# A change to a kernel

A Trainium2 kernel in Tile. Each change is traced through the code before it is run; then its result is given, and at the end why.

## The inputs

From the reference program:

~~~python
D_MODEL = 1024
BATCH = 1
SEQ = 256
DEPTH = 2
W_LRU = D_MODEL // 2
LRU_BLOCKS = 8
LRU_C = 8.0
CONV_K = 4
SSM_HEAD_DIM = 64
SSM_D_INNER = D_MODEL
SSM_HEADS = SSM_D_INNER // SSM_HEAD_DIM
SSM_GROUPS = 2
SSM_STATE = 128
SSM_CHUNK = 128
SSM_CONV_CH = SSM_D_INNER + 2 * SSM_GROUPS * SSM_STATE
ATTN_HEAD_DIM = 64
ATTN_Q_HEADS = (D_MODEL // 2) // ATTN_HEAD_DIM
ATTN_KV_HEADS = 2
WINDOW = 128
ATTN_BLOCK = WINDOW
MIX_WIDTH = W_LRU + SSM_D_INNER + ATTN_Q_HEADS * ATTN_HEAD_DIM
_SEG = (W_LRU, W_LRU,
        SSM_D_INNER, SSM_CONV_CH, SSM_HEADS,
        ATTN_Q_HEADS * ATTN_HEAD_DIM,
        ATTN_KV_HEADS * ATTN_HEAD_DIM,
        ATTN_KV_HEADS * ATTN_HEAD_DIM)
IN_COLS = sum(_SEG)
SPLIT_POINTS = tuple(int(v) for v in np.cumsum(_SEG)[:-1])
PEER_HEADS = 8
PEER_NKEYS = 128
PEER_EXPERTS = PEER_NKEYS * PEER_NKEYS
PEER_DKEY = 128
PEER_TOPK = 16
PEER_CHUNK = 128
DN_ALPHA = (2 * DEPTH) ** 0.25
DN_BETA = (8 * DEPTH) ** -0.25
LN_EPS = 1e-5
~~~

The reference program's inputs, by name, type and shape:

~~~text
x: float32 [1, 256, 1024]
emb_ln_g: float32 [1024]
emb_ln_b: float32 [1024]
w_in: float32 [2, 1024, 4368]
rg_conv_w: float32 [2, 4, 512]
rg_conv_b: float32 [2, 512]
rg_wa: float32 [2, 8, 64, 64]
rg_ba: float32 [2, 512]
rg_wx: float32 [2, 8, 64, 64]
rg_bx: float32 [2, 512]
rg_lambda: float32 [2, 512]
ssm_conv_w: float32 [2, 4, 1536]
ssm_conv_b: float32 [2, 1536]
ssm_dt_bias: float32 [2, 16]
ssm_a_log: float32 [2, 16]
ssm_d: float32 [2, 16]
ssm_norm_g: float32 [2, 1024]
attn_sinks: float32 [2, 8]
w_out: float32 [2, 2048, 1024]
ln1_g: float32 [2, 1024]
ln1_b: float32 [2, 1024]
peer_wq: float32 [2, 1024, 1024]
peer_keys: float32 [2, 2, 128, 64]
peer_u: float32 [2, 16384, 1024]
peer_v: float32 [2, 16384, 1024]
ln2_g: float32 [2, 1024]
ln2_b: float32 [2, 1024]
~~~

## The kernel

This version passes the check below. Parts that the changes do not touch are left out, as marked.

~~~python
from contextlib import ExitStack
import concourse.bass as bass
import concourse.tile as tile
from concourse import mybir
from concourse._compat import with_exitstack
F32 = mybir.dt.float32
F32R = mybir.dt.float32r
BF16 = mybir.dt.bfloat16
F16 = mybir.dt.float16
U32 = mybir.dt.uint32
AF = mybir.ActivationFunctionType
OP = mybir.AluOpType
AX = mybir.AxisListType
D = 1024
SEQ = 256
DEPTH = 2
KD = D // 128
EPS = 1e-5
ALPHA = float((2 * DEPTH) ** 0.25)
NEG = -1e30
N_XBC, N_Z, N_RGX, N_RGG, N_QKV = 12, 8, 4, 4, 6
N_IN = 1 + N_XBC + N_Z + N_RGX + N_RGG + N_QKV
N_OUT = 16
N_WQ = 8
N_W = N_IN + N_OUT + N_WQ
_PP = {}
# ... lines 27 to 31 left out
PPW = _off
_RB = {"dtb": (0, 16), "alog": (16, 16), "dsk": (32, 16), "sink": (48, 8)}
RBW = 56
R_RAW = 4
LOOK = 2
HEAD = 3
GS = float(2 ** 15)
PACE = 1.4
@with_exitstack
def trunk(ctx, tc, x, wst, ut, vr, pp_d, rb_d, lnrow, bd_d, keys_d, out):
    nc = tc.nc
    PE, ACT, DVE, POOL, SP = nc.tensor, nc.scalar, nc.vector, nc.gpsimd, nc.sync
    const = ctx.enter_context(tc.tile_pool(name="const", bufs=1))
    hpool = ctx.enter_context(tc.tile_pool(name="hpool", bufs=1))
    stream = ctx.enter_context(tc.tile_pool(name="stream", bufs=1))
    psum = ctx.enter_context(tc.tile_pool(name="psum", bufs=1, space=bass.MemoryType.PSUM))
    dram = ctx.enter_context(tc.tile_pool(name="dram", bufs=1, space=bass.MemoryType.DRAM))
    items = []
    index = {}
    def item(key, ap, kind="w"):
        index[key] = len(items)
        items.append((ap, kind))
    h_dram = []
    for l in range(DEPTH):
        hd = dram.tile([2, 128, D], F32, name=f"hd{l}")
        h_dram.append(hd)
    def row(i):
        return bass.AP(tensor=lnrow.tensor, offset=lnrow.offset + i * D, ap=[[0, 128], [1, D]])
    for l in range(DEPTH):
        for i in range(N_IN + N_OUT):
            item(("w", l, i), wst[l, i])
        item(("g1", l), row(2 + 4 * l), "r")
        item(("b1", l), row(3 + 4 * l), "r")
        for i in range(N_IN + N_OUT, N_W):
            item(("w", l, i), wst[l, i])
        for j in range(128):
            item(("u", l, j), ut[l, j])
        for j in range(128):
            item(("v", l, j), vr[l, :, j])
        for tb in range(2):
            item(("h", l, tb), h_dram[l][tb], "r")
        item(("g2", l), row(4 + 4 * l), "r")
        item(("b2", l), row(5 + 4 * l), "r")
    on_pool = set()
    for l in range(DEPTH):
        on_pool.update(index["w", l, i] for i in (0, 1, 14, 16, 18, N_IN + N_OUT, N_IN + N_OUT + 1))
        on_pool.update(index["u", l, j] for j in range(2, 52) if j % 3)
    st = dict(nd=0, ns=0)
    raws, splits, done = {}, {}, set()
    def pump_dma():
        first = 0
        while st["nd"] < len(items):
            n = st["nd"]
            if n - R_RAW >= 0 and (n - R_RAW) not in done:
                return
            raw = stream.tile([128, D], F32, name="raw", bufs=R_RAW)
            SP.dma_start(out=raw, in_=items[n][0])
            raws[n] = raw
            st["nd"] += 1
    def pump_split(upto):
        while st["ns"] <= min(upto, len(items) - 1):
            n = st["ns"]
            if items[n][1] == "w":
                pump_dma()
                if n not in raws:
                    return
                raw = raws.pop(n)
                hi = stream.tile([128, D], F32R, name="hi", bufs=LOOK + 1)
                lo = stream.tile([128, D], F32R, name="lo", bufs=LOOK + 1)
                ACT.activation(hi, raw, AF.Copy)
                (POOL if n in on_pool else DVE).tensor_tensor(lo, raw, hi.bitcast(F32), op=OP.subtract)
                splits[n] = (hi, lo)
                done.add(n)
                pump_dma()
            st["ns"] += 1
    def weights(key, ahead=True):
        n = index[key]
        pump_split(n)
        if ahead:
            pump_split(n + LOOK)
        return splits.pop(n)
    def rawtile(key):
        n = index[key]
        pump_dma()
        return raws[n]
    def rawdone(key):
        n = index[key]
        raws.pop(n)
        done.add(n)
        pump_dma()
    mixp = tc.tile_pool(name="mix0", bufs=1)
    mix = mixp.__enter__()
    jp = mix.tile([128, 128], F32, name="jp")
    POOL.iota(jp, pattern=[[1, 128]], base=0, channel_multiplier=-1, allow_small_or_imprecise_dtypes=True)
    ident = const.tile([128, 128], F32, name="ident")
    POOL.tensor_scalar(ident, jp, 0.0, None, op0=OP.is_equal)
    iota2 = const.tile([128, 128, 2], F16, name="iota2")
    iota16 = const.tile([128, 16, 16], BF16, name="iota16")
    identb = const.tile([128, 128], BF16, name="identb")
    tri_le = const.tile([128, 128], F32, name="tri_le")
    tri_gt = const.tile([128, 128], F32, name="tri_gt")
    tri_gr = const.tile([128, 128], F32R, name="tri_gr")
    mask0 = const.tile([128, 4, 128], BF16, name="mask0")
    mask1 = const.tile([128, 2, 2, 128], BF16, name="mask1")
    pp = const.tile([128, DEPTH, PPW], F32, name="pp")
    rb = const.tile([128, DEPTH, RBW], F32, name="rb")
    kbd = const.tile([128, DEPTH, 128], F32, name="kbd")
    def P(name, l, i, n=1):
        o, _ = _PP[name]
        return pp[:, l, o + i:o + i + n]
    def RB(name, l):
        o, w = _RB[name]
        return rb[:, l, o:o + w]
    def make_consts():
        POOL.iota(iota2, pattern=[[1, 128], [0, 2]], base=0, channel_multiplier=0, allow_small_or_imprecise_dtypes=True)
        POOL.iota(iota16, pattern=[[1, 16], [0, 16]], base=0, channel_multiplier=0, allow_small_or_imprecise_dtypes=True)
        POOL.tensor_scalar(identb, jp, 0.0, None, op0=OP.is_equal)
        POOL.tensor_scalar(tri_le, jp, 0.0, None, op0=OP.is_ge)
        POOL.tensor_scalar(tri_gt, jp, 0.0, None, op0=OP.is_lt)
        POOL.tensor_scalar(tri_gr, jp, 0.0, None, op0=OP.is_lt)
        for i in range(4):
            POOL.tensor_scalar(mask0[:, i, :], jp, 0.0, NEG, op0=OP.is_gt, op1=OP.mult)
        for i in range(2):
            POOL.tensor_scalar(mask1[:, i, 0, :], jp, 0.0, NEG, op0=OP.is_le, op1=OP.mult)
            POOL.tensor_scalar(mask1[:, i, 1, :], jp, 0.0, NEG, op0=OP.is_gt, op1=OP.mult)
    def load_params():
        POOL.dma_start(out=pp, in_=pp_d.rearrange("l p w -> p l w"))
        POOL.dma_start(out=rb, in_=bass.AP(tensor=rb_d.tensor, offset=rb_d.offset,
                                           ap=[[0, 128], [RBW, DEPTH], [1, RBW]]))
        for i in range(2):
            SP.dma_start(out=kbd[i * 64:(i + 1) * 64, :, :], in_=keys_d[:, i].rearrange("l d k -> d l k"))
    def mm(ps, lhsT, rhs, start, stop):
        PE.matmul(ps, lhsT, rhs, start=start, stop=stop)
    def bank(shape, name="w"):
        return psum.tile(shape, F32, name="w", bufs=4)
    def acc_bank():
        return psum.tile([128, 512], F32, name="acc", bufs=4)
    def layer_norm(h, pool, pre, gb, store, nxt=None, final=False, after=None, unit=1.0):
        ring = isinstance(gb[0], tuple)
        g, b = (rawtile(k) for k in gb) if ring else gb
        with tc.high_priority():
            hT = layer_norm_(h, pool, pre, g, b, store, nxt and index[nxt], final, after, unit)
        for k in gb if ring else ():
            rawdone(k)
        return hT
    warm = const.tile([128, 2], F32, name="warm")
    def load_sqrt(src):
        ACT.activation(warm[:, 1:2], src.bitcast(F32), AF.Sqrt, scale=0.0)
    def layer_norm_(h, pool, pre, g, b, store, nxt, final, after, unit):
        hT = None
        if not final:
            hTh = hpool.tile([128, KD, SEQ], F32R, name="hTh")
            hTl = hpool.tile([128, KD, SEQ], F32R, name="hTl")
            hT = (hTh, hTl)
        xg = pool.tile([128, 2, D], F32, name="sz")
        sq = pool.tile([128, 2, D], F32, name="xdt")
        sm = pool.tile([128, 2, 2], F32, name="ln_sm")
        mv = pool.tile([128, 2, 2], F32, name="ln_mv")
        nw = pool.tile([128, 2, 4], F32, name="ln_nw")
        stats = pool.tile([128, 2, 2, 6], F32, name="ln_st") if pre is None else None
        half = [slice(0, 512), slice(512, 1024)]
        pss = {}
        def n4(tb):
            return (nw[:, tb, i:i + 1] for i in range(4))
        def r(tb, c):
            if pre is None:
                DVE.bn_stats(stats[:, tb, c, :], h[:, tb, half[c]])
            else:
                pre(tb, c, sm[:, tb, c:c + 1])
        def mean(tb):
            if pre is None:
                DVE.bn_aggr(mv[:, tb, :], stats[:, tb].rearrange("p c s -> p (c s)"))
            else:
                DVE.tensor_scalar(mv[:, tb, 0:1], sm[:, tb, 0:1], sm[:, tb, 1:2], -1.0 / D, op0=OP.add, op1=OP.mult)
                ACT.activation(sq[:, tb, :], h[:, tb, :], AF.Square, bias=mv[:, tb, 0:1], accum_out=mv[:, tb, 1:2])
        def var(tb):
            v, s, y, t = n4(tb)
            if pre is None:
                DVE.tensor_scalar(v, mv[:, tb, 1:2], EPS, None, op0=OP.add)
            else:
                DVE.tensor_scalar(v, mv[:, tb, 1:2], 1.0 / (D * unit * unit), EPS, op0=OP.mult, op1=OP.add)
            ACT.activation(s, v, AF.Sqrt)
        def s1(tb, c):
            DVE.scalar_tensor_tensor(xg[:, tb, half[c]], h[:, tb, half[c]], mv[:, tb, 0:1], g[:, half[c]],
                                     op0=OP.subtract if pre is None else OP.add, op1=OP.mult)
        def nr(tb, i):
            v, s, y, t = n4(tb)
            if i == 0:
                DVE.reciprocal(y, s)
            elif i == 1:
                DVE.scalar_tensor_tensor(t, y, v, y, op0=OP.mult, op1=OP.mult)
            elif i == 2:
                DVE.tensor_scalar(t, t, -0.5 / unit, 1.5 / unit, op0=OP.mult, op1=OP.add)
            else:
                DVE.tensor_tensor(y, y, t, op=OP.mult)
        def s2(tb, c):
            v, s, y, t = n4(tb)
            DVE.scalar_tensor_tensor(h[:, tb, half[c]], xg[:, tb, half[c]], y, b[:, half[c]], op0=OP.mult, op1=OP.add)
            if final:
                SP.dma_start(out=store[tb][:, half[c]], in_=h[:, tb, half[c]])
                return
            ps = bank([128, 4, 128])
            for i in range(4):
                k = c * 4 + i
                PE.transpose(ps[:, i, :], h[:, tb, k * 128:(k + 1) * 128], ident)
            pss[tb, c] = ps
            ACT.activation(hTh[:, c * 4:c * 4 + 4, tb * 128:(tb + 1) * 128], ps, AF.Copy)
        def lo(tb, c):
            if not final:
                o = (slice(None), slice(c * 4, c * 4 + 4), slice(tb * 128, (tb + 1) * 128))
                DVE.tensor_tensor(hTl[o], pss[tb, c], hTh[o].bitcast(F32), op=OP.subtract)
        def p(i):
            if not final:
                pump_split(nxt + i)
        order = LN_ORDER[0 if pre is None else 2 if final else 1]
        with tc.manual_schedule(engines={DVE.engine, ACT.engine}):
            for f, *a in order:
                dict(r=r, m=mean, v=var, s=s1, n=nr, o=s2, l=lo, p=p)[f](*a)
            if after:
                after()
        if store is not None and not final:
            for tb in range(2):
                SP.dma_start(out=store[tb], in_=h[:, tb, :])
        return hT
    def seq(t):
        return [(w[0],) + tuple(int(ch) for ch in w[1:]) for w in t.split()]
    LN_ORDER = (
        seq("r00 r01 m0 v0 s00 s01 n00 r10 n01 r11 n02 m1 n03 v1 o00 o01 s10 n10 s11 n11 l00 n12 p1 n13 o10 o11 l01 l10 l11 p2"),
        seq("r00 r01 m0 s00 s01 v0 r10 n00 r11 n01 m1 n02 n03 o00 v1 o01 s10 n10 s11 n11 n12 n13 p1 o10 o11 l00 l01 l10 l11 p2"),
        seq("r00 r01 m0 s00 s01 v0 n00 n01 n02 r10 n03 r11 m1 s10 s11 v1 o00 n10 o01 n11 n12 n13 o10 o11"))
    class Background:
        def __init__(self):
            self.q = []
        def add(self, g):
            self.q.append(g)
        def step(self, n=1):
            while n and self.q:
                try:
                    next(self.q[0])
                    n -= 1
                except StopIteration:
                    self.q.pop(0)
        def drain(self):
            while self.q:
                self.step(1)
    def proj_T(w, hT, ps, first=False):
        hi, lo = w
        hTh, hTl = hT
        if first:
            for n, (a, b) in enumerate(((hi, hTh), (lo, hTh), (hi, hTl))):
                for k in range(KD):
                    mm(ps, a[:, k * 128:(k + 1) * 128], b[:, k, :], n == 0 and k == 0, n == 2 and k == KD - 1)
            return
        for k in range(KD):
            s = slice(k * 128, (k + 1) * 128)
            mm(ps, hi[:, s], hTh[:, k, :], k == 0, False)
            mm(ps, hi[:, s], hTl[:, k, :], False, False)
            mm(ps, lo[:, s], hTh[:, k, :], False, k == KD - 1)
    def newton_rsqrt(pool, v, n):
        s = pool.tile([128, n], F32, name="rs_s")
        y = pool.tile([128, n], F32, name="rs_y")
        ACT.activation(s, v, AF.Sqrt)
        DVE.reciprocal(y, s)
        DVE.tensor_tensor(s, y, y, op=OP.mult)
        DVE.tensor_tensor(s, s, v, op=OP.mult)
        DVE.tensor_scalar(s, s, -0.5, 1.5, op0=OP.mult, op1=OP.add)
        DVE.tensor_tensor(y, y, s, op=OP.mult)
        return y
    def log1p_exp_neg_abs(pool, o, xin, n, tag):
        a = pool.tile([128, n], F32, name=tag + "_a")
        e = pool.tile([128, n], F32, name=tag + "_e")
        q = pool.tile([128, n], F32, name=tag + "_q")
        ACT.activation(a, xin, AF.Abs)
        ACT.activation(e, a, AF.Exp, scale=-1.0)
        DVE.tensor_scalar(a, e, 2.0, None, op0=OP.add)
        DVE.reciprocal(a, a)
        DVE.tensor_tensor(e, e, a, op=OP.mult)
        DVE.tensor_tensor(a, e, e, op=OP.mult)
# ... lines 310 to 312 left out
        DVE.scalar_tensor_tensor(q, q, 1.0, e, op0=OP.add, op1=OP.mult)
        DVE.tensor_scalar(o, xin, 0.0, None, op0=OP.max)
        DVE.scalar_tensor_tensor(o, q, 2.0, o, op0=OP.mult, op1=OP.add)
    def layer_consts(l, mix):
        av = mix.tile([128, 16], F32, name="av")
        sp4 = mix.tile([128, 4], F32, name="sp4")
        sp8 = mix.tile([128, 4], F32, name="sp8")
        sp2 = mix.tile([128, 4], F32, name="sp2")
        hba = mix.tile([128, 8], F32, name="hba")
        lamn = mix.tile([128, 4], F32, name="lamn")
        ACT.activation(av, RB("alog", l), AF.Exp)
        DVE.tensor_scalar(lamn, P("lam", l, 0, 4), -1.0, None, op0=OP.mult)
        log1p_exp_neg_abs(mix, sp8, lamn, 4, "lm")
        DVE.tensor_scalar(sp2, sp8, 2.0, None, op0=OP.mult)
        DVE.tensor_scalar(sp4, sp8, -4.0, None, op0=OP.mult)
        DVE.tensor_scalar(hba, P("rba", l, 0, 8), 0.5, None, op0=OP.mult)
        return av, sp2, sp4, hba
    def mixer(l, mix, h, hT, pre):
        hTh, hTl = hT
        bg, bg2 = Background(), Background()
        yTh = mix.tile([128, 16, SEQ], F32R, name="yTh")
        yTl = mix.tile([128, 16, SEQ], F32R, name="yTl")
        xs = mix.tile([128, N_XBC, SEQ], F32, name="xs")
        dt = mix.tile([128, 2, 16], F32, name="dt")
        da = mix.tile([128, 2, 16], F32, name="da")
        das = mix.tile([128, 2, 2, 16], F32R, name="das")
        av, sp2, sp4, hba = pre if pre else layer_consts(l, mix)
        bda = mix.tile([128, 2, 4, 128], F32, name="bda")
        DVE.memset(bda, 0.0)
        for i in range(2):
            for hf in range(2):
                (POOL if l else SP).dma_start(out=bda[hf * 64:(hf + 1) * 64, i, :, hf * 64:(hf + 1) * 64],
                               in_=bd_d[l, i, hf].rearrange("b c d -> c b d"))
        odec = mix.tile([128, 2, 16], F32, name="odec")
        def dt_task(ps):
            dtT = mix.tile([16, SEQ], F32, name="dtT")
            ACT.activation(dtT, ps[0:16, :], AF.Copy)
            pd = bank([128, 2, 16])
            for tb in range(2):
                PE.transpose(pd[:, tb, :], dtT[:, tb * 128:(tb + 1) * 128], ident[0:16, 0:16])
            yield
            DVE.tensor_tensor(dt, pd, RB("dtb", l)[:, None, :].to_broadcast([128, 2, 16]), op=OP.add)
            dr = mix.tile([128, 2, 16], F32, name="dt_raw")
            DVE.tensor_copy(dr, dt)
            log1p_exp_neg_abs(mix, dt.rearrange("p a b -> p (a b)"), dr.rearrange("p a b -> p (a b)"), 32, "sp")
            DVE.scalar_tensor_tensor(da, dt, -1.0, av[:, None, :].to_broadcast([128, 2, 16]),
                                     op0=OP.mult, op1=OP.mult)
            ACT.activation(das[:, 0], da, AF.Copy)
            DVE.tensor_tensor(das[:, 1], da, das[:, 0].bitcast(F32), op=OP.subtract)
            yield
            yield
        def conv(o, xp, w0, bias=None):
            if bias is None:
                DVE.tensor_scalar(o, xp[:, 0:SEQ], w0(0), None, op0=OP.mult)
            else:
                DVE.tensor_scalar(o, xp[:, 0:SEQ], w0(0), bias, op0=OP.mult, op1=OP.add)
            for i in range(1, 4):
                DVE.scalar_tensor_tensor(o, xp[:, i:i + SEQ], w0(i), o, op0=OP.mult, op1=OP.add)
        pads = []
        for i in range(4):
            xp_ = mix.tile([128, SEQ + 4], F32, name=f"xp{i}")
            POOL.memset(xp_[:, 0:4], 0.0)
            pads.append(xp_[:, 1:SEQ + 4])
        def ssm_conv(blk, xp):
            conv(xs[:, blk, :], xp, lambda i: P("scw", l, blk * 4 + i))
            ACT.activation(xs[:, blk, :], xs[:, blk, :], AF.Silu, bias=P("scb", l, blk))
            yield
        y = mix.tile([128, 2, D], F32, name="y")
        xdt = mix.tile([128, 2, D], F32, name="xdt")
        cbm = mix.tile([128, 2, 2, 128], F32, name="cbm")
        bnat = mix.tile([128, 2, 128], F32, name="bnat")
        sz = mix.tile([128, 2, D], F32, name="sz")
        hd = lambda ap: ap.rearrange("p (h d) -> p h d", d=64)
        bc = lambda ap, n: ap[:, :, None].to_broadcast([128, n, 64])
        def ssm_core():
# ... lines 388 to 432 left out
            for g in range(2):
# ... lines 434 to 437 left out
                tmp = mix.tile([128, 512], F32, name="yoff")
# ... lines 439 to 441 left out
            def seg(c, q):
                srs = []
                for i in range(2):
                    sr = mix.tile([128, 4, 128], F32R, name="sr", bufs=2)
                    DVE.tensor_tensor(sr, tri_le[:, None, :].to_broadcast([128, 4, 128]),
                                      das[:, i, c, q * 4:q * 4 + 4, None].bitcast(F32).to_broadcast([128, 4, 128]),
                                      op=OP.mult)
                    srs.append(sr)
                return srs
            def dec(sr):
                ps = bank([128, 512])
                for i in range(2):
                    mm(ps, tri_gr, sr[i].rearrange("p a b -> p (a b)"), i == 0, i == 1)
                e = mix.tile([128, 4, 128], F32, name="dece", bufs=2)
                ACT.activation(e.rearrange("p a b -> p (a b)"), ps, AF.Exp)
                return e
# ... lines 458 to 481 left out
        def ssm_final():
            ss = mix.tile([128, 4], F32, name="ss")
            for tb in range(2):
                DVE.tensor_tensor(y[:, tb, :], y[:, tb, :], sz[:, tb, :], op=OP.mult)
                yield
                for g in range(2):
                    cs = slice(g * 512, (g + 1) * 512)
                    ACT.activation(sz[:, tb, cs], y[:, tb, cs], AF.Square,
                                   accum_out=ss[:, tb * 2 + g:tb * 2 + g + 1])
            yield
            DVE.tensor_scalar(ss, ss, 1.0 / 512.0, EPS, op0=OP.mult, op1=OP.add)
            r = newton_rsqrt(mix, ss, 4)
            yield
            for tb in range(2):
                for g in range(2):
                    cs = slice(g * 512, (g + 1) * 512)
                    DVE.tensor_scalar(y[:, tb, cs], y[:, tb, cs], r[:, tb * 2 + g:tb * 2 + g + 1], None, op0=OP.mult)
                yield
            for bp in range(4):
                ps = bank([128, 2, 2, 128])
                for i in range(2):
                    b = bp * 2 + i
                    for tb in range(2):
                        PE.transpose(ps[:, i, tb, :], y[:, tb, b * 128:(b + 1) * 128], ident)
                yield
                for i in range(2):
                    b = bp * 2 + i
                    src = ps[:, i].rearrange("p a b -> p (a b)")
                    ACT.activation(yTh[:, 8 + b, :], src, AF.Copy, scale=P("ng", l, b))
                    DVE.scalar_tensor_tensor(yTl[:, 8 + b, :], src, P("ng", l, b), yTh[:, 8 + b, :].bitcast(F32),
                                             op0=OP.mult, op1=OP.subtract)
                yield
        xc = mix.tile([128, 4, SEQ], F32, name="xc")
        gg = mix.tile([128, 4, SEQ], F32, name="gg")
        rr = mix.tile([128, 4, SEQ], F32, name="rr")
        ii = mix.tile([128, 4, SEQ], F32, name="ii")
        aa = mix.tile([128, 4, SEQ], F32, name="aa")
        def rg_conv(blk, xp):
            conv(xc[:, blk, :], xp, lambda i: P("rgw", l, blk * 4 + i), P("rgb", l, blk))
            yield
# ... lines 522 to 557 left out
        qT = mix.tile([128, 4, SEQ], F32, name="qT")
        kT = mix.tile([128, SEQ], F32, name="kT")
        vT = mix.tile([128, SEQ], F32, name="vT")
        vn = mix.tile([128, 2, 128], F32, name="vn")
        def attn():
# ... lines 563 to 568 left out
            small = mix.tile([128, 4, 2, 8], F32, name="at_small")
# ... lines 570 to 572 left out
            def shape(n):
                return 4 // (n + 1), 128 * (n + 1)
            def heads(ap, n, s_):
                per, _ = shape(n)
                return ap.rearrange("p (v h) -> p v h", v=2)[:, :, s_ * per:(s_ + 1) * per]
# ... lines 578 to 590 left out
            def stage_b(n, s_):
                per, w = shape(n)
                pr = mix.tile([128, 2, 512], F32, name="probs", bufs=2)
                for kv, ps in enumerate(state[n, s_]):
# ... lines 595 to 599 left out
                    for i in range(per):
                        ACT.activation(pr[:, kv, i * w:(i + 1) * w], ps[:, i, :],
                                       AF.Exp, bias=ng[:, n, h0 + i:h0 + i + 1], scale=0.125,
                                       accum_out=rs[:, n, h0 + i:h0 + i + 1])
                e = heads(es[:, n, :], n, s_)
                DVE.tensor_tensor(e, heads(sink, n, s_), heads(ng[:, n, :], n, s_), op=OP.add)
                ACT.activation(e, e, AF.Exp)
                state[n, s_] = pr
            def stage_c(n, s_):
                pr = state[n, s_]
                per, w = shape(n)
                r = heads(rs[:, n, :], n, s_)
                DVE.tensor_tensor(r, r, heads(es[:, n, :], n, s_), op=OP.add)
                DVE.reciprocal(r, r)
                prf = pr.rearrange("p v (h w) -> p v h w", w=w)
                DVE.tensor_tensor(prf, prf, r[:, :, :, None].to_broadcast([128, 2, per, w]), op=OP.mult)
            def stage_d(n, s_):
                pr = state[n, s_]
                pTs = []
                for x in range(2):
                    pt = bank([128, 4, 128])
                    for i in range(4):
                        src = pr[:, x, i * 128:(i + 1) * 128] if n == 0 else \
                            pr[:, i // 2, (i % 2) * 256 + x * 128:(i % 2) * 256 + x * 128 + 128]
                        PE.transpose(pt[:, i, :], src, ident)
                    pT = mix.tile([128, 512], F32, name="pT", bufs=2)
                    ACT.activation(pT, pt.rearrange("p a b -> p (a b)"), AF.Copy)
                    pTs.append(pT)
                state[n, s_] = pTs
            def stage_e(n, s_):
                qs = slice(n * 128, (n + 1) * 128)
                per, w = shape(n)
                pTs = state.pop((n, s_))
                po = bank([128, per, 128])
                with tc.manual_schedule(engines={PE.engine}):
                    for kk in range(n + 1):
                        for kv in range(2):
                            hs = slice(kv * 64, (kv + 1) * 64)
                            src = pTs[kv] if n == 0 else pTs[kk][:, kv * 256:(kv + 1) * 256]
                            mm(po[hs].rearrange("p a b -> p (a b)"), vn[:, kk, hs], src, kk == 0, kk == n)
                ys = slice(4 + s_ * per, 4 + (s_ + 1) * per)
                ACT.activation(yTh[:, ys, qs], po, AF.Copy)
                DVE.tensor_tensor(yTl[:, ys, qs], po, yTh[:, ys, qs].bitcast(F32), op=OP.subtract)
            for st_, u in ("a0 b0 a1 c0 b1 d0 a2 c1 e0 b2 d1 c2 e1 d2 e2").split():
                dict(a=stage_a, b=stage_b, c=stage_c, d=stage_d, e=stage_e)[st_](*units[int(u)])
                yield
        order = [8, 9, 10, 11, 0, 1, 2, 3, 4, 5, 6, 7]
        for n, blk in enumerate(order):
            ps = bank([128, SEQ])
            proj_T(weights(("w", l, n if n < 4 else n + 1)), hT, ps, n == 0)
            xp = pads[n % 4]
            ACT.activation(xp[:, 3:3 + SEQ], ps, AF.Copy)
            bg.add(ssm_conv(blk, xp))
            bg.step(1)
            if n == 3:
                ps = bank([128, SEQ])
                proj_T(weights(("w", l, 4)), hT, ps)
                dtt = dt_task(ps)
            if n == 4:
# ... lines 659 to 663 left out
        for blk in range(4):
            ps = bank([128, SEQ])
            proj_T(weights(("w", l, n0 + blk)), hT, ps)
            ACT.activation(pads[blk][:, 3:3 + SEQ], ps, AF.Copy)
            for _ in rg_conv(blk, pads[blk]):
                pass
            bg.step(RX)
        n0 += N_RGX
        for blk in range(4):
            ps = bank([128, SEQ])
            proj_T(weights(("w", l, n0 + blk)), hT, ps)
            ACT.activation(gg[:, blk, :], ps, AF.Copy)
            bg.step(RA)
        n0 += N_RGG
        bg2.add(rg_core())
        for i in range(6):
            ps = bank([128, SEQ])
            proj_T(weights(("w", l, n0 + i)), hT, ps)
            dst = qT[:, i, :] if i < 4 else (kT if i == 4 else vT)
            ACT.activation(dst, ps, AF.Copy)
            bg.step(RA)
            bg2.step(RB2)
        n0 += N_QKV
        bg2.add(attn())
        for nh in range(2):
            pz = [acc_bank() for _ in range(2)]
            for kp in range(4):
                hi, lo = weights(("w", l, n0 + nh * 4 + kp))
                for kk in range(2):
                    k = kp * 2 + kk
                    cs = slice(kk * 512, (kk + 1) * 512)
                    for tb in range(2):
                        ts = slice(tb * 128, (tb + 1) * 128)
                        mm(pz[tb], hTh[:, k, ts], hi[:, cs], k == 0, False)
                        mm(pz[tb], hTh[:, k, ts], lo[:, cs], False, False)
                        mm(pz[tb], hTl[:, k, ts], hi[:, cs], False, k == KD - 1)
                bg.step(RA)
                bg2.step(RB2)
            for tb in range(2):
                ACT.activation(sz[:, tb, nh * 512:(nh + 1) * 512], pz[tb], AF.Silu)
        n0 += N_Z
        bg.add(ssm_final())
        po = [[acc_bank() for _ in range(2)] for _ in range(2)]
        oorder = list(range(0, 16))
        def out_mm(i, kb, w, tb):
            hi, lo = w
            ts = slice(tb * 128, (tb + 1) * 128)
            for nh in range(2):
                cs = slice(nh * 512, (nh + 1) * 512)
                mm(po[tb][nh], yTh[:, kb, ts], hi[:, cs], i == 0, False)
                mm(po[tb][nh], yTh[:, kb, ts], lo[:, cs], False, False)
                mm(po[tb][nh], yTl[:, kb, ts], hi[:, cs], False, i == N_OUT - 1)
        for i, kb in enumerate(oorder):
            if i == N_OUT - HEAD:
                break
            need = {0: "rg_core", 4: "attn", 8: "ssm_final"}.get(kb)
            w = weights(("w", l, n0 + i))
            while need and any(g.__name__ == need for g in bg.q + bg2.q):
                (bg if need == "ssm_final" else bg2).step(1)
            for tb in range(2):
                out_mm(i, kb, w, tb)
            bg.step(RA)
            bg2.step(RB2)
        bg.drain()
        last = [(i, weights(("w", l, n0 + i), False)) for i in range(N_OUT - HEAD, N_OUT)]
        load_sqrt(last[0][1][0][:, 0:1])
        for tb in range(2):
            for i, w in last:
                out_mm(i, oorder[i], w, tb)
        return po
    RA, RB2, RX = 2, 2, 1
    def peer(l, pool, hT):
        hTh, hTl = hT
        act = pool.tile([128, 64, SEQ, 2], F32, name="act")
        TG = 4
        ijT = pool.tile([128, SEQ // TG, 2, TG], F16, name="ijT")
        gT = pool.tile([128, SEQ // TG, 2, TG], F16, name="gT")
        def view(slot, n):
            return act.rearrange("p a t e -> p (a t e)")[:, slot * SEQ:(slot + n) * SEQ]
        qT = view(120, 8).rearrange("p (a b) -> p a b", b=SEQ)
        for hh in range(8):
            ps = bank([128, SEQ])
            proj_T(weights(("w", l, N_IN + N_OUT + hh)), hT, ps, hh == 0)
            ACT.activation(qT[:, hh, :], ps, AF.Copy)
        scs = [view(104 + 8 * tb, 8).rearrange("p (h i k) -> p h i k", i=2, k=128) for tb in range(2)]
        for tb in range(2):
            for hq in range(2):
                ps = [bank([128, 4, 128]) for _ in range(2)]
                with tc.manual_schedule(engines={PE.engine}):
                    for hh in range(4):
                        for i in range(2):
                            hs = slice(i * 64, (i + 1) * 64)
                            mm(ps[i][:, hh, :], qT[hs, hq * 4 + hh, tb * 128:(tb + 1) * 128], kbd[hs, l, :],
                               True, True)
                for i in range(2):
                    ACT.activation(scs[tb][:, hq * 4:hq * 4 + 4, i, :], ps[i], AF.Copy)
        def top16(vals, idx, src):
            DVE.max(vals[:, 0:8], src)
            DVE.max_index(idx[:, 0:8], vals[:, 0:8], src)
            DVE.match_replace(src, vals[:, 0:8], src, -3e38)
            DVE.max(vals[:, 8:16], src)
            DVE.max_index(idx[:, 8:16], vals[:, 8:16], src)
        def routing(tb, stage):
# ... lines 767 to 777 left out
            fp = view(base + 6, 1)[:, 0:128]
            sm = view(base + 6, 1)[:, 128:144]
            ex = view(base + 7, 1)[:, 0:128].rearrange("p (h k) -> p h k", k=16)
            gr = view(base + 7, 1)[:, 128:256]
# ... lines 782 to 791 left out
            if stage == 2:
                yield from select(tb, tf, pab, bs, bp, px, py, fx, fy, fp, sm, ex, gr, oh, tx)
                return
            DVE.tensor_copy(tf, ti)
# ... lines 796 to 802 left out
            for hh in range(8):
                top16(bs[:, hh, :], bp[:, hh * 16:hh * 16 + 16], cand[:, hh, :])
                yield
        def select(tb, tf, pab, bs, bp, px, py, fx, fy, fp, sm, ex, gr, oh, tx):
            DVE.tensor_tensor(ex, bs, bs[:, :, 0:1].to_broadcast([128, 8, 16]), op=OP.subtract)
            yield
            ACT.activation(ex, ex, AF.Exp)
# ... lines 810 to 814 left out
            yield
            DVE.scalar_tensor_tensor(fx, fy, 12.0, fx, op0=OP.subtract, op1=OP.max)
            DVE.tensor_scalar(fy, fx, 4.0, 48.0, op0=OP.mult, op1=OP.add)
            DVE.scalar_tensor_tensor(fy, fx, 16.0, fy, op0=OP.mult, op1=OP.min)
            DVE.tensor_copy(pab[:, 0, :], fx)
            DVE.tensor_tensor(pab[:, 1, :], fp, fy, op=OP.subtract)
            DVE.tensor_reduce(sm[:, 0:8], ex, axis=AX.X, op=OP.add)
            DVE.reciprocal(sm[:, 8:16], sm[:, 0:8])
            DVE.tensor_tensor(ex, ex, sm[:, 8:16, None].to_broadcast([128, 8, 16]), op=OP.mult)
            yield
            gs = slice(tb * 128 // TG, (tb + 1) * 128 // TG)
            grp = lambda ap: ap.rearrange("p (g t) -> p g t", t=TG)
            for i in range(2):
                ACT.activation(tx, tf[:, :, i, :, None].to_broadcast([128, 8, 16, 16]).rearrange("p h a k -> p a h k"),
                               AF.Copy)
                DVE.tensor_tensor(oh.rearrange("p a (h k) -> p a h k", k=16),
                                  pab[:, i, None, :].to_broadcast([128, 16, 128]).rearrange("p a (h k) -> p a h k", k=16),
                                  iota16[:, :, None, :].to_broadcast([128, 16, 8, 16]), op=OP.is_equal)
                yield
                DVE.tensor_tensor(oh, oh, tx.rearrange("p a h k -> p a (h k)"), op=OP.mult)
# ... lines 835 to 849 left out
        def gates(t0):
            g = t0 // TG
            eq = pool.tile([128, 2, TG // 2, 128, 2], F16, name="eq", bufs=2)
            A = pool.tile([128, 2, TG // 2, 128, 2], F16, name="ga", bufs=2)
            sh = [128, TG, 128, 2]
            def pairs(ap):
                return ap.rearrange("p c (a e) -> p (c a) e", e=2)[:, :, None, :].to_broadcast(sh)
            DVE.tensor_tensor(eq.rearrange("p c a k e -> p (c a) k e"), iota2[:, None, :, :].to_broadcast(sh),
                              pairs(ijT[:, g]), op=OP.is_equal)
            DVE.tensor_tensor(A.rearrange("p c a k e -> p c (a k) e"),
                              eq[:, 0].rearrange("p a k e -> p (a k) e")[:, None].to_broadcast([128, 2, TG * 64, 2]),
                              pairs(gT[:, g]), op=OP.mult)
            return A, eq
        def wmm(A, eq):
            ps = bank([128, TG, 128])
            for i in range(TG):
                for c in range(2):
                    mm(ps[:, i, :], A[:, c, i // 2, :, i % 2], eq[:, 1, i // 2, :, i % 2], c == 0, c == 1)
            return ps
        def apply(t0, ps):
            c = state["c"]
            v = act[:, :, t0:t0 + TG, :].rearrange("p a t e -> p t a e")
            g = ps.rearrange("p t (a e) -> p t a e", e=2)
            c //= 2
            if c > 0:
                DVE.tensor_tensor(v[:, :, 0:c], v[:, :, 0:c], g[:, :, 0:c], op=OP.mult)
            if c < 64:
                ACT.activation(v[:, :, c:64], g[:, :, c:64], AF.Copy)
            state["t"] = t0 + TG
        def wgen():
            prev = {}
            ng = SEQ // TG
            for i in range(ng + 2):
                if i < ng:
                    prev[i] = gates(i * TG)
                if 0 <= i - 1 < ng:
                    prev[i - 1] = wmm(*prev[i - 1])
                if i >= 2:
                    apply((i - 2) * TG, prev.pop(i - 2))
                state["n"] = i + 1
                yield
        def uevac(jp_, ps):
            j = jp_ * 2
            a = act[:, jp_].rearrange("p t e -> p e t")
            t = state["t"]
            if t > 0:
                ACT.activation(ps[:, :, 0:t], ps[:, :, 0:t], AF.Gelu)
                DVE.tensor_tensor(a[:, :, 0:t], a[:, :, 0:t], ps[:, :, 0:t], op=OP.mult)
            if t < SEQ:
                ACT.activation(a[:, :, t:SEQ], ps[:, :, t:SEQ], AF.Gelu)
            state["c"] = j + 2
        def route():
# ... lines 902 to 905 left out
            for _ in routing(1, 0):
                more = next(choice, 0) is None
                yield 1.5 if more else 1.0
            for _ in choice:
                yield 0.5
# ... lines 911 to 920 left out
        for jp_ in range(64):
            ps = psum.tile([128, 2, SEQ], F32, name="acc", bufs=4)
            for i in range(2):
                j = jp_ * 2 + i
                proj_T(weights(("u", l, j)), hT, ps[:, i, :])
                if steps:
                    credit += PACE
                    while steps and credit > 0:
                        w = next(steps, None)
                        if w is None:
                            steps, credit = None, 0.0
                            order.__exit__(None, None, None)
                        else:
                            credit -= w
                else:
                    credit += min(1.0, (SEQ // TG + 3 - state["n"]) / (128 - j))
                    if credit >= 1:
# ... lines 938 to 940 left out
        bg.drain()
        po = [[acc_bank() for _ in range(2)] for _ in range(2)]
        early = [[pool.tile([128, w], F32R, name=nm, bufs=2) for _ in range(2)]
                 for nm, w in (("eq", 512), ("ga", 512))]
        ring = []
        def gslot(jp_):
            if jp_ < 2:
                return early[jp_]
            if not ring:
                ring.extend(hpool.tile([128, 4, 2 * SEQ], F32R, name=nm) for nm in ("hTh", "hTl"))
            return [r[:, jp_ % 4, :] for r in ring]
        def gsplit(jp_):
            gh, gl = gslot(jp_)
            gh, gl = (g.rearrange("p (e t) -> p e t", e=2) for g in (gh, gl))
            src = act[:, jp_].rearrange("p t e -> p e t")
            ACT.activation(gh, src, AF.Copy)
            DVE.tensor_tensor(gl, src, gh.bitcast(F32), op=OP.subtract)
        for jp_ in range(2):
            gsplit(jp_)
        def v_mm(j, w, tb):
            hi, lo = w
            o = (j % 2) * SEQ + tb * 128
            a, b = (g[:, o:o + 128] for g in gslot(j // 2))
            for nh in range(2):
                cs = slice(nh * 512, (nh + 1) * 512)
                mm(po[tb][nh], a, hi[:, cs], j == 0, False)
                mm(po[tb][nh], a, lo[:, cs], False, False)
                mm(po[tb][nh], b, hi[:, cs], False, j == 127)
        for j in range(128 - HEAD):
            if j % 2 == 0 and j // 2 + 2 < 64:
                gsplit(j // 2 + 2)
            w = weights(("v", l, j))
            for tb in range(2):
                v_mm(j, w, tb)
        last = [(j, weights(("v", l, j), False)) for j in range(128 - HEAD, 128)]
        load_sqrt(last[0][1][0][:, 0:1])
        for tb in range(2):
            for j, w in last:
                v_mm(j, w, tb)
        return po
    h = mix.tile([128, 2, D], F32, name="h")
    gb = mix.tile([128, 2, D], F32, name="y")
    for i in range(2):
        SP.dma_start(out=h[:, i, :], in_=x[i * 128:(i + 1) * 128, :])
        SP.dma_start(out=gb[:, i, :], in_=row(i))
    pump_dma()
    load_params()
    consts = []
    hT = layer_norm(h, mix, None, (gb[:, 0, :], gb[:, 1, :]), None, ("w", 0, 0),
                    after=lambda: consts.append(layer_consts(0, mix)))
    make_consts()
    for l in range(DEPTH):
        po = mixer(l, mix, h, hT, consts.pop() if consts else None)
        def resid(tb, nh, acc, po=po, h=h):
            cs = slice(nh * 512, (nh + 1) * 512)
            DVE.scalar_tensor_tensor(h[:, tb, cs], h[:, tb, cs], ALPHA, po[tb][nh], op0=OP.mult, op1=OP.add,
                                     accum_out=acc)
        hT = layer_norm(h, mix, resid, (("g1", l), ("b1", l)), h_dram[l], ("w", l, N_IN + N_OUT))
        mixp.__exit__(None, None, None)
        with tc.tile_pool(name=f"peer{l}", bufs=1) as pool:
            po = peer(l, pool, hT)
        mixp = tc.tile_pool(name=f"mix{l + 1}", bufs=1)
        mix = mixp.__enter__()
        h = mix.tile([128, 2, D], F32, name="h")
        def resid2(tb, nh, acc, po=po, h=h, l=l):
            cs = slice(nh * 512, (nh + 1) * 512)
            DVE.scalar_tensor_tensor(h[:, tb, cs], rawtile(("h", l, tb))[:, cs], ALPHA * GS, po[tb][nh],
                                     op0=OP.mult, op1=OP.add, accum_out=acc)
            if nh:
                rawdone(("h", l, tb))
        last = l == DEPTH - 1
        outs = [out[tb * 128:(tb + 1) * 128, :] for tb in range(2)]
        hT = layer_norm(h, mix, resid2, (("g2", l), ("b2", l)), outs if last else None,
                        None if last else ("w", l + 1, 0), final=last, unit=GS)
    mixp.__exit__(None, None, None)
def _layout(inp):
    import numpy as np
    L = DEPTH
# ... lines 1019 to 1026 left out
    def blocks(a):
        n = a.shape[2] // 128
        return a.reshape(L, KD, 128, n, 128).transpose(0, 3, 2, 1, 4).reshape(L, n, 128, D)
    def headperm(a, axis):
        s = list(a.shape)
        v = a.reshape(s[:axis] + [2, 4, 64] + s[axis + 1:])
        return np.swapaxes(v, axis, axis + 1).reshape(s)
# ... lines 1034 to 1044 left out
    def chan(a):
        a = np.asarray(a)
        return a.reshape(L, a.shape[1] // 128, 128).transpose(0, 2, 1)
    def taps(a):
        a = np.asarray(a)
        n = a.shape[2] // 128
        return a.reshape(L, 4, n, 128).transpose(0, 3, 2, 1).reshape(L, 128, 4 * n)
# ... lines 1052 to 1056 left out
    for l in range(L):
        rows += [np.asarray(inp[n])[l] for n in ("ln1_g", "ln1_b", "ln2_g", "ln2_b")]
    lnrow = np.stack(rows)
    bd = np.stack([np.asarray(inp["rg_wa"]), np.asarray(inp["rg_wx"])], 1)
    bd = bd.reshape(L, 2, 4, 2, 64, 64).transpose(0, 1, 3, 2, 4, 5)
    keys = np.asarray(inp["peer_keys"]).transpose(0, 1, 3, 2)
    return {"x": c(np.asarray(inp["x"])[0]), "wst": c(wst), "ut": c(ut), "vr": c(vr),
            "pp": c(pp), "rb": c(rbv), "lnrow": c(lnrow), "bd": c(bd), "keys": c(keys)}
def kernel(**inputs):
    import concourse.bacc as _bacc
# ... lines 1067 to 1069 left out
    for name, a in _layout(inputs).items():
        arrays[f"in_{name}"] = a
        args.append(nc.dram_tensor(f"in_{name}", a.shape, mybir.dt.from_np(a.dtype), kind="ExternalInput").ap())
    args.append(nc.dram_tensor("out", (SEQ, D), F32, kind="ExternalOutput").ap())
# ... lines 1074 to 1078 left out
~~~

## The check

Each version is built for the chip and then run in the instruction-level simulator with its race detector on. The run must end, and the outputs must be finite and agree with the reference within bounds. A version can fail by a data race, a semaphore race, a deadlock, NaN or inf, wrong values, a read of memory that it has not written, or a refusal by the build. The simulator fills memory that was never written with NaN and refuses most reads of bytes that still belong to an earlier tile. Tile gives a tile its slot at its first write; tiles of one tag take their slots in the order in which the code first writes them, while other ready work may be reordered; a deadlock over slots is found when the kernel is built. The race detector takes semaphore waits and drains, with what follows from them, as order. Queue order serves between TensorE's matmuls and transposes, except in the row-tile case below; on another engine it does not order a compute instruction's write after an earlier compute instruction's read, whatever the distance. It also counts as data races, when nothing orders them, two engines on one PSUM bank and 32-partition quadrant, reads included; two matmuls from different row tiles of one tiling mode into one bank and quadrant; and two Pool instructions in which different Q7 cores both read or both write the same 16 partitions, the cores being counted from each operand's start partition. A wait on an engine's compute instruction covers its earlier compute instructions. Most reads of SBUF or PSUM bytes last written under another tensor's name are refused, padding included.

## Change 1, to the kernel above

~~~diff
--- before.py
+++ after.py
@@ -74,7 +74,7 @@
         item(("b2", l), row(5 + 4 * l), "r")
     on_pool = set()
     for l in range(DEPTH):
-        on_pool.update(index["w", l, i] for i in (0, 1, 14, 16, 18, N_IN + N_OUT, N_IN + N_OUT + 1))
+        on_pool.update(index["w", l, i] for i in (14, 16, 18))
         on_pool.update(index["u", l, j] for j in range(2, 52) if j % 3)
     st = dict(nd=0, ns=0)
     raws, splits, done = {}, {}, set()
@@ -125,9 +125,10 @@
     POOL.iota(jp, pattern=[[1, 128]], base=0, channel_multiplier=-1, allow_small_or_imprecise_dtypes=True)
     ident = const.tile([128, 128], F32, name="ident")
     POOL.tensor_scalar(ident, jp, 0.0, None, op0=OP.is_equal)
+    identb = const.tile([128, 128], BF16, name="identb")
+    POOL.tensor_scalar(identb, jp, 0.0, None, op0=OP.is_equal)
     iota2 = const.tile([128, 128, 2], F16, name="iota2")
     iota16 = const.tile([128, 16, 16], BF16, name="iota16")
-    identb = const.tile([128, 128], BF16, name="identb")
     tri_le = const.tile([128, 128], F32, name="tri_le")
     tri_gt = const.tile([128, 128], F32, name="tri_gt")
     tri_gr = const.tile([128, 128], F32R, name="tri_gr")
@@ -145,7 +146,6 @@
     def make_consts():
         POOL.iota(iota2, pattern=[[1, 128], [0, 2]], base=0, channel_multiplier=0, allow_small_or_imprecise_dtypes=True)
         POOL.iota(iota16, pattern=[[1, 16], [0, 16]], base=0, channel_multiplier=0, allow_small_or_imprecise_dtypes=True)
-        POOL.tensor_scalar(identb, jp, 0.0, None, op0=OP.is_equal)
         POOL.tensor_scalar(tri_le, jp, 0.0, None, op0=OP.is_ge)
         POOL.tensor_scalar(tri_gt, jp, 0.0, None, op0=OP.is_lt)
         POOL.tensor_scalar(tri_gr, jp, 0.0, None, op0=OP.is_lt)
@@ -243,10 +243,13 @@
         def p(i):
             if not final:
                 pump_split(nxt + i)
+        def keep(tb, n):
+            for _ in range(n):
+                mm(bank([128, 512]), identb, h[:, tb, 768:1024].bitcast(BF16), True, True)
         order = LN_ORDER[0 if pre is None else 2 if final else 1]
         with tc.manual_schedule(engines={DVE.engine, ACT.engine}):
             for f, *a in order:
-                dict(r=r, m=mean, v=var, s=s1, n=nr, o=s2, l=lo, p=p)[f](*a)
+                dict(r=r, m=mean, v=var, s=s1, n=nr, o=s2, l=lo, p=p, k=keep)[f](*a)
             if after:
                 after()
         if store is not None and not final:
@@ -256,9 +259,9 @@
     def seq(t):
         return [(w[0],) + tuple(int(ch) for ch in w[1:]) for w in t.split()]
     LN_ORDER = (
-        seq("r00 r01 m0 v0 s00 s01 n00 r10 n01 r11 n02 m1 n03 v1 o00 o01 s10 n10 s11 n11 l00 n12 p1 n13 o10 o11 l01 l10 l11 p2"),
-        seq("r00 r01 m0 s00 s01 v0 r10 n00 r11 n01 m1 n02 n03 o00 v1 o01 s10 n10 s11 n11 n12 n13 p1 o10 o11 l00 l01 l10 l11 p2"),
-        seq("r00 r01 m0 s00 s01 v0 n00 n01 n02 r10 n03 r11 m1 s10 s11 v1 o00 n10 o01 n11 n12 n13 o10 o11"))
+        seq("r00 r01 m0 v0 s00 s01 n00 n01 r10 n02 r11 n03 m1 v1 o00 s10 o01 s11 n10 n11 n12 n13 o10 p0 o11 l00 l01 l10 l11 p1 p2"),
+        seq("r00 r01 m0 s00 s01 v0 r10 n00 n01 n02 n03 o00 o01 k08 r11 m1 s10 s11 v1 l00 n10 n11 n12 n13 o10 o11 p0 l01 l10 l11 p1 p2"),
+        seq("r00 r01 m0 s00 s01 v0 r10 n00 n01 n02 n03 o00 o01 r11 m1 s10 s11 v1 n10 n11 n12 n13 o10 o11"))
     class Background:
         def __init__(self):
             self.q = []
@@ -705,10 +708,10 @@
         bg.add(ssm_final())
         po = [[acc_bank() for _ in range(2)] for _ in range(2)]
         oorder = list(range(0, 16))
-        def out_mm(i, kb, w, tb):
+        def out_mm(i, kb, w, tb, nhs=(0, 1)):
             hi, lo = w
             ts = slice(tb * 128, (tb + 1) * 128)
-            for nh in range(2):
+            for nh in nhs:
                 cs = slice(nh * 512, (nh + 1) * 512)
                 mm(po[tb][nh], yTh[:, kb, ts], hi[:, cs], i == 0, False)
                 mm(po[tb][nh], yTh[:, kb, ts], lo[:, cs], False, False)
@@ -728,8 +731,9 @@
         last = [(i, weights(("w", l, n0 + i), False)) for i in range(N_OUT - HEAD, N_OUT)]
         load_sqrt(last[0][1][0][:, 0:1])
         for tb in range(2):
-            for i, w in last:
-                out_mm(i, oorder[i], w, tb)
+            for nh in range(2):
+                for i, w in last:
+                    out_mm(i, oorder[i], w, tb, (nh,))
         return po
     RA, RB2, RX = 2, 2, 1
     def peer(l, pool, hT):
@@ -957,11 +961,11 @@
             DVE.tensor_tensor(gl, src, gh.bitcast(F32), op=OP.subtract)
         for jp_ in range(2):
             gsplit(jp_)
-        def v_mm(j, w, tb):
+        def v_mm(j, w, tb, nhs=(0, 1)):
             hi, lo = w
             o = (j % 2) * SEQ + tb * 128
             a, b = (g[:, o:o + 128] for g in gslot(j // 2))
-            for nh in range(2):
+            for nh in nhs:
                 cs = slice(nh * 512, (nh + 1) * 512)
                 mm(po[tb][nh], a, hi[:, cs], j == 0, False)
                 mm(po[tb][nh], a, lo[:, cs], False, False)
@@ -975,8 +979,9 @@
         last = [(j, weights(("v", l, j), False)) for j in range(128 - HEAD, 128)]
         load_sqrt(last[0][1][0][:, 0:1])
         for tb in range(2):
-            for j, w in last:
-                v_mm(j, w, tb)
+            for nh in range(2):
+                for j, w in last:
+                    v_mm(j, w, tb, (nh,))
         return po
     h = mix.tile([128, 2, D], F32, name="h")
     gb = mix.tile([128, 2, D], F32, name="y")
~~~

### Trace

1. Hunks in diff order.
- `on_pool`: w items 0, 1, N_IN+N_OUT and N_IN+N_OUT+1 move their `lo` subtract from Pool to DVE. Rings `raw` (4), `hi` and `lo` (3 each).
- `identb` is declared and written just after `ident`; the write leaves `make_consts`.
- New `keep(tb, n)`: n matmuls into `bank([128, 512])`, PSUM tag `w` (4 slots), reading `identb` and `h`.
- `LN_ORDER`: three new orders, with `k08` in the second only and `p0` in the first two.
- `out_mm` and `v_mm` take `nhs`; the three tail weights run with nh outside i or j. Banks `po[tb][nh]`.

2. Ring question: can the tail order stall the three weight slots? `last` holds three hi/lo pairs, and all three are needed until tb=1, nh=1. The next split writes `hi` only after those matmuls end. `p0` comes after `r11` in order 1, and `r11` itself waits for `po[1][1]`. No tail matmul depends on an instruction from `layer_norm_`, so no cycle forms. Each bank still receives `start` from i == 0 (or j == 0), far earlier, and its final `stop` from the last i or j. The accumulation sum is the same.

3. Raw ring in order 1. The first query weight has n-4 = output weight 14, which is done; the second has output weight 15, done. The third needs g1, which `rawdone` frees after the norm; `pump_split` then meets `if n not in raws: return` and leaves quietly. For the second norm, w0 needs h0, released at `r01`, and w1 needs h1, released at `r11`. `p0` and `p1` follow `r11`. `pump_split(nxt + 0)` just splits one item earlier than `p1` would have. This closes.

4. DVE taking the `lo` subtracts: operands are `raw` F32, `hi.bitcast(F32)` and an F32R output, all SBUF from partition 0. The same call form runs on DVE for other items. In the manual DVE/ACT order, ACT's `hi` write is emitted before the subtract, so the two queues agree. Closed.

5. Data order of the lists. Order 0: `r10 r11 m1 v1` precede `s10`, and `n00..n03` precede `o00`. Order 1: `v0` precedes `n00`; `n03` precedes `o00`; `r11 m1 s10 s11 v1` precede `n10`. Order 2: the same chain without l, p or k. Each `l` follows its own `o`. In order 2 `r10` reads `rawtile(("h", l, 1))` before `rawdone` at `r11`. No step reads a value that is made later, and every half appears once.

6. PSUM slots. Order 0 holds four `w` banks after `o00 o01 o10 o11`, exactly four, and `l00` needs no further bank. Order 1: `o00` and `o01` hold two; the eight keep banks rotate through the other two, each released after its only matmul. `l00` releases one before `o10` and `o11`, so at most three are held then. No slot deadlock.

7. Matmul shapes. `h[:, tb, 768:1024]` is 256 F32 columns; bitcast to BF16 it is 512 columns. Stationary `identb` is [128, 128] BF16. Output is [128, 512] F32, 2048 bytes, one bank. Moving limit 512 is met. `identb` is written on Pool from `jp`, which is written by the earlier iota; Tile orders the PE read behind it. The `const` footprint does not change.

8. Who writes the bytes `k08` reads? `o01` writes `h[:, 0, 512:1024]` by `scalar_tensor_tensor`, just before `k08`. Tile adds the wait DVE to PE. These bytes are written under the same tile, so this is neither a stale nor an unwritten read. The later `r11` touches `h[:, 1]`.

9. What values does the bitcast yield? Each F32 supplies two BF16 halves. The high half is the truncated number and is finite. The low half is mantissa bits 15..0 read as sign, eight exponent bits (14..7) and seven fraction bits. A normalised F32 result after `op0=OP.mult, op1=OP.add` has practically arbitrary low mantissa bits. All eight exponent bits are ones in about 1 of 256 values, and that pattern is NaN, or inf when the fraction is zero. With 128 × 256 = 32768 low halves, about 128 elements are NaN or inf. The chance that none occurs is negligible.

10. Does the identity keep these apart? A matmul computes `lhsT.T @ rhs`, as the Trainium skill's TensorE page states. Output column n sums over all 128 partitions of rhs column n times identity entries, zeros included. Zero times NaN or inf is NaN. A low-half column contains at least one such element with chance 1 - (255/256)^128, about 0.39. So about 100 of the 256 low-half columns become NaN over all 128 rows, in every one of the eight matmuls, in both layers.

11. Can the NaN leak into results? The keep tile is never read. The next owner of the bank writes with `start` on its first matmul, which overwrites by the PSUM page's `first_mm` rule, or uses transposes. Its readers read only what it wrote. The final output therefore stays finite. The non-finite values exist only in the matmul's input and in its PSUM output.

12. Remaining places. PE writes keep banks while DVE reads `po` banks: different tags, different banks. All keep matmuls span the full array, so no row tiles mix. Reuse of the `w` slots between keep matmuls is PE to PE, covered by queue order. `load_sqrt` keeps its place and operand.

13. Weighing. Synchronisation, slots, shapes and sums close. The one fault is certain in data: NaN and inf arise on the way in the first `k08`, after layer 0's mixer. Whether the check stops there or looks only at outputs decides the verdict; finiteness in intermediate matmul results is the likely point of failure. The forecast is that NaN is reported at the keep matmul, with a pass possible if only outputs are inspected.

Verdict before the run: it produces NaN or inf (chance of passing: 34 in 100).

### Result

The version produced NaN or inf.

~~~text
NonfiniteError: h_91 has 131 nan elements, 0.19989013671875%
~~~

## Trying a fix

Step 9 found it: `h_91` is `h`, read in `keep` through `bitcast(BF16)`. The 131 NaN elements are 0.19989% of 128 × 512 = 65536 halves, near its estimate of 128. The repair needs finite operands that still depend on `o01`; reading `h` as F32 supplies both.

~~~diff
--- before.py
+++ after.py
@@ -246,5 +246,5 @@
         def keep(tb, n):
             for _ in range(n):
-                mm(bank([128, 512]), identb, h[:, tb, 768:1024].bitcast(BF16), True, True)
+                mm(bank([128, 256]), ident, h[:, tb, 768:1024], True, True)
         order = LN_ORDER[0 if pre is None else 2 if final else 1]
         with tc.manual_schedule(engines={DVE.engine, ACT.engine}):
~~~

The values of `h` written at `o01` are finite as F32, and `ident` is F32 like the other operand, a pairing the routing matmuls with `qT` and `kbd` already use. The output of 256 F32 columns stays in one bank, and the `w` slots rotate as before. `identb` keeps its earlier place and its other uses. What remains is a second fault that the early stop hid, in the new norm orders or the split tails; none is seen. Chance of passing: 88 in 100.

The patched version passed the check.

The pass confirms that the operand read as F32 is finite and that no second fault showed; the patched version was not run on a chip. It cures the fault and keeps eight matmuls behind `o01`, giving up the BF16 operand and 512-column output. No printed line now reads `identb`, so "its other uses" guesses at left-out lines, and nothing printed needs its earlier write. No other printed place needs mending.

## Why change 1 failed

A bitcast converts nothing, so each half of a live F32 word must itself be a finite BF16 number. The rule is the simulator's, as the message shows: an operand with NaN stops the run even where nothing reads the product. Before the change no printed line read `h` as BF16. On a chip only scratch PSUM would hold NaN: no line reads the keep tile, and for the bank's next owner the PSUM page says a `first_mm` matmul overwrites (not run).

The trace in hindsight. The forecast was right, and step 9 decided it. Step 10's 0.39 and about 100 columns recount to 0.394 and 101. Step 13 expected the stop in "intermediate matmul results", but the message counts NaN in the operand. That also settles its doubt, "Whether the check stops there or looks only at outputs": the check stops on the way. The patched version then ran to the end and passed, which bears out the closings on slots, order and sums in steps 2 to 6 and 12. No deciding step rests on left-out lines.

To carry over. When a matmul, even a dummy, reads live F32 data bitcast to BF16, count how many low halves have an all-ones exponent: this simulator checks the operand for NaN as the instruction reads it, even if nothing reads the result.
